# A change to a kernel

A Trainium2 kernel in raw Bass. Each change is traced through the code before it is run; then its result is given, and at the end why.

## The inputs

From the reference program:

~~~python
D_MODEL = 1024
BATCH = 1
SEQ = 1024
DEPTH = 2
N_MIXERS = 2
N_ATTN_LAYERS = (DEPTH + 1) // 2
N_MLSTM_LAYERS = DEPTH // 2
ATTN_HEADS = 16
ATTN_HEAD_DIM = D_MODEL // ATTN_HEADS
DILATION_PATTERNS = ((128, 1), (512, 4), (2048, 16))
N_GROUPS = len(DILATION_PATTERNS)
ATTN_GROUP_WIDTH = ATTN_HEADS * ATTN_HEAD_DIM
ATTN_IN_WIDTH = 3 * N_GROUPS * ATTN_GROUP_WIDTH
REL_BUCKETS = 32
REL_MAX_DISTANCE = 2048
MLSTM_HEADS = 4
MLSTM_V_DIM = D_MODEL // MLSTM_HEADS
MLSTM_QK_DIM = MLSTM_V_DIM // 2
MLSTM_CHUNK = 64
CONV_WIDTH = 4
MLSTM_QK_WIDTH = 2 * MLSTM_HEADS * MLSTM_QK_DIM
MLSTM_VW = MLSTM_HEADS * MLSTM_V_DIM
MLSTM_IN_WIDTH = MLSTM_QK_WIDTH + MLSTM_VW + D_MODEL + 2 * MLSTM_HEADS
D_FF = 4 * D_MODEL
EPS = 1e-6
kernel_name = "hybrid_dilated_attn_mlstm_trunk"
_drawn_inputs = setup_inputs
def setup_inputs(seed: int = 0) -> dict:
    key = jax.random.key(seed)
    ks = jax.random.split(key, 20)
    f32 = jnp.float32
    res_scale = (2.0 * DEPTH) ** -0.5
    nrm = lambda k, shape, sc: jax.random.normal(k, shape, f32) * sc
    f_bias = jnp.linspace(3.0, 6.0, MLSTM_HEADS, dtype=f32)
    gate_bias = jnp.concatenate([
        nrm(ks[9], (N_MLSTM_LAYERS, MLSTM_HEADS), 0.1),
        f_bias[None] + nrm(ks[10], (N_MLSTM_LAYERS, MLSTM_HEADS), 0.1)], axis=-1)
    return {
        "x": nrm(ks[0], (BATCH, SEQ, D_MODEL), 1.0),
        "mixer_norm": 1.0 + nrm(ks[1], (DEPTH, D_MODEL), 0.02),
        "mlp_norm": 1.0 + nrm(ks[2], (DEPTH, D_MODEL), 0.02),
        "rel_bias": nrm(ks[3], (REL_BUCKETS, N_GROUPS, ATTN_HEADS), 0.5),
        "attn_w_in": nrm(ks[4], (N_ATTN_LAYERS, D_MODEL, ATTN_IN_WIDTH), D_MODEL ** -0.5),
        "attn_q_gain": 1.0 + nrm(ks[5], (N_ATTN_LAYERS, N_GROUPS, ATTN_HEAD_DIM), 0.02),
        "attn_k_gain": 1.0 + nrm(ks[6], (N_ATTN_LAYERS, N_GROUPS, ATTN_HEAD_DIM), 0.02),
        "attn_w_out": nrm(ks[7], (N_ATTN_LAYERS, ATTN_GROUP_WIDTH, D_MODEL), ATTN_GROUP_WIDTH ** -0.5 * res_scale),
        "mlstm_w_in": nrm(ks[8], (N_MLSTM_LAYERS, D_MODEL, MLSTM_IN_WIDTH), D_MODEL ** -0.5),
        "mlstm_gate_bias": gate_bias,
        "mlstm_conv_w": nrm(ks[11], (N_MLSTM_LAYERS, CONV_WIDTH, MLSTM_QK_WIDTH), CONV_WIDTH ** -0.5),
        "mlstm_conv_b": nrm(ks[12], (N_MLSTM_LAYERS, MLSTM_QK_WIDTH), 0.02),
        "mlstm_out_gain": 1.0 + nrm(ks[13], (N_MLSTM_LAYERS, MLSTM_HEADS, MLSTM_V_DIM), 0.02),
        "mlstm_w_out": nrm(ks[14], (N_MLSTM_LAYERS, MLSTM_VW, D_MODEL), MLSTM_VW ** -0.5 * res_scale),
        "mlp_w_in": nrm(ks[15], (DEPTH, D_MODEL, D_FF), D_MODEL ** -0.5),
        "mlp_w_out": nrm(ks[16], (DEPTH, D_FF, D_MODEL), D_FF ** -0.5 * res_scale),
    }
def setup_inputs(seed=0):
    import zlib
    import numpy as np
    out = dict(_drawn_inputs(seed))
    spreads = {}
    factors = {'mixer_norm': 7.587,
     'mlp_norm': 3.364,
     'attn_q_gain': 8.0,
     'attn_k_gain': 8.0,
     'mlstm_conv_b': 200.0,
     'mlstm_out_gain': 186.36}
    for name, (base, spread) in spreads.items():
        noise = np.random.default_rng([zlib.crc32(name.encode()), seed]).standard_normal(out[name].shape)
        drawn = base * np.exp(spread * noise) if base else spread * noise
        out[name] = __import__('jax').numpy.asarray(drawn.astype(out[name].dtype))
    for name, factor in factors.items():
        out[name] = (out[name] * factor).astype(out[name].dtype)
    return out
~~~

## The kernel

This version passes the check below. Parts that the changes do not touch are left out, as marked.

~~~python
import math
from contextlib import ExitStack, contextmanager
import numpy as np
import concourse.bass as bass
from concourse import mybir
F32 = mybir.dt.float32
F32R = mybir.dt.float32r
ALU = mybir.AluOpType
ACT = mybir.ActivationFunctionType
AX = mybir.AxisListType
P = 128
DM = 1024
SEQ = 1024
KT = DM // P
TT = SEQ // P
HALF = 512
EPS = 1e-6
GROUPS = ((128, 1), (512, 4), (2048, 16))
NG = len(GROUPS)
HEADS = 16
HD = DM // HEADS
PAIRS = HEADS // 2
SECTIONS = PAIRS * NG
# ... lines 24 to 48 left out
def split_matmul(pe, out, a_hi, a_lo, b_hi, b_lo, first, last):
    pe.matmul(out, a_hi, b_hi, start=first, stop=False)
    pe.matmul(out, a_hi, b_lo, start=False, stop=False)
    return pe.matmul(out, a_lo, b_hi, start=False, stop=last)
def perm_view(ap, g, width):
    if g == 0:
        return ap
    return ap.rearrange("p (i r) -> p r i", r=GROUPS[g][1])
def perm_dest(buf, g, t0, width):
    if g == 0:
        return buf[:, t0:t0 + width]
    d = GROUPS[g][1]
    if g == 1:
        n, i0 = t0 // HALF, (t0 % HALF) // d
        return buf.rearrange("p (r n i) -> p r n i", r=d, n=2)[:, :, n, i0:i0 + width // d]
    return buf.rearrange("p (r i) -> p r i", r=d)[:, :, t0 // d:(t0 + width) // d]
# ... lines 65 to 79 left out
    def sem(name):
        made.append(nc.alloc_semaphore(name=prefix + name))
        return made[-1]
# ... lines 83 to 89 left out
        self.x_tiles, self.total, self.ring, self.wait_final = x_tiles, total, ring, wait_final
        self.squared, self.accumulated = sem("squared"), sem("accumulated")
    def square(self, act, n):
        for half in range(2):
# ... lines 94 to 100 left out
        for half in range(2):
# ... lines 102 to 111 left out
        self.x_tiles, self.rstd, self.ones, self.ring, self.banks = x_tiles, total, ones, ring, banks
        self.hT_hi, self.hT_lo, self.gain_dram = hT_hi, hT_lo, gain_dram
# ... lines 114 to 132 left out
    def wait_all(self, eng):
        eng.wait_ge(self.even_lo, KT)
        eng.wait_ge(self.odd_lo, KT)
# ... lines 136 to 172 left out
        sb = lambda n, s, d=F32: ctx.enter_context(nc.sbuf_tensor(n, s, d))
        sem = ctx.enter_context(phase_semaphores(nc, "const_"))
# ... lines 175 to 177 left out
        ps = ctx.enter_context(nc.psum_tensor("bias_ps", [HEADS, NG, HALF], F32))
# ... lines 179 to 220 left out
    for st in range(LAST_SUPER + 1):
        for j in range(TT):
            step(st, j)
# ... lines 224 to 235 stand in the diff
        sb = lambda n, s, d=F32: ctx.enter_context(nc.sbuf_tensor(n, s, d))
        ps = lambda n, s: ctx.enter_context(nc.psum_tensor(n, s, F32))
        sem = ctx.enter_context(phase_semaphores(nc, "at_"))
        W3 = 3 * P
        raw = sb("raw", [P, 4, W3])
        w_hi = sb("w_hi", [P, 2, KT, W3], F32R)
        w_lo = sb("w_lo", [P, 2, KT, W3], F32R)
        gains = sb("gains", [P, 2, NG])
        qk_hi = sb("qk_hi", [P, 2, 2, SEQ], F32R)
        qk_lo = sb("qk_lo", [P, 2, 2, SEQ], F32R)
        v_hi = sb("v_hi", [P, 3, P], F32R)
        v_lo = sb("v_lo", [P, 3, P], F32R)
        sq = sb("sq", [P, 2 * P])
        qkn = sb("qkn", [P, 2, 2 * P])
        ss = sb("ss", [P, 4])
        var = sb("var", [P, 4])
        rs = sb("rs", [P, 4])
        held = sb("held", [P, 1])
        minus_half = sb("minus_half", [P, 4])
        bias = [sb(f"bias{g}", [P, 2, 2 * P if g < 2 else P]) for g in range(NG)]
        pT_hi = sb("pT_hi", [P, 2, 2 * P], F32R)
        pT_lo = sb("pT_lo", [P, 2, 2 * P], F32R)
# ... lines 258 to 266 stand in the diff
        grown = sb("grown", [64, NG, 2, 16])
        part = sb("part", [64, NG, 2, 16])
# ... lines 269 to 291 stand in the diff
        compact_in = [sem(f"compact_in{g}") for g in range(2)]
        merge, diff_done, grown_done, share_done = sem("merge"), sem("diff_done"), sem("grown_done"), sem("share_done")
        share_out, wbc_in = sem("share_out"), [sem(f"wbc_in{i}") for i in range(2)]
        y_step, y_out = sem("y_step"), sem("y_out")
        set_done, half_set = sem("set_done"), sem("half_set")
        norm = NormInput(nc, ctx, "attn", sem, buffers.x_tiles, total, norm_gain, ones,
                         [ring[:], qkn[:].rearrange("p a c -> p (a c)"), bias[1][:].rearrange("p h k -> p (h k)")], [ps_p, ps_o], hT_hi, hT_lo)
        block = ctx.enter_context(nc.Block())
        def has_unit(st, j, back):
            return TT <= TT * st + j - back < TT * (SECTIONS + 1)
# ... lines 302 to 307 stand in the diff
        def _(sp):
            norm.load(sp)
            sp.dma_start(gains[0:HD, 0, :], q_gain).then_inc(gains_in, 16)
            sp.dma_start(gains[HD:P, 0, :], q_gain).then_inc(gains_in, 16)
            sp.dma_start(gains[0:HD, 1, :], k_gain).then_inc(gains_in, 16)
            sp.dma_start(gains[HD:P, 1, :], k_gain).then_inc(gains_in, 16)
            for n in range(TT + 4):
                if n >= 4:
                    sp.wait_ge(w_lo_done, n - 3)
                sp.dma_start(raw[:, n % 4], wqkv[n]).then_inc(raw_in[n % 4], 16)
# ... lines 318 to 323 stand in the diff
                if j == 2 and st < SECTIONS:
                    g, pair = st % NG, st // NG
                    if st >= NG:
                        sp.wait_ge(neg_done, TT * N - 2 * TT)
                    if st == 1:
                        norm.wait_all(sp)
# ... lines 330 to 364 left out
                if j == 0 and st >= 5 and (st - 5) % NG == 0:
                    pair = (st - 5) // NG
# ... lines 367 to 370 left out
                if j == 5 and st >= 5 and (st - 5) % NG == 0:
                    pair, par = (st - 5) // NG, ((st - 5) // NG) % 2
                    sp.wait_ge(y_step, 5 * pair + 5)
                    sp.dma_start(yT_dram[pair], o_raw[0][:, par, :]).then_inc(y_out, 16)
            run_supersteps(step)
            sp.wait_ge(y_out, 16 * PAIRS)
        @block.tensor
        def _(pe):
            def step(st, j):
                N = st
# ... lines 381 to 471 stand in the diff
        def _(act):
            def hi_part(n, slot, par, k):
                act.copy(w_hi[:, par, k, :], raw[:, slot, :]).then_inc(w_hi_done, 1)
            act.wait_ge(set_done, 2)
            norm.roots(act)
            for k in range(KT):
                act.wait_ge(raw_in[k % 4], 16 * (k // 4 + 1))
# ... lines 479 to 481 left out
            norm.wait_all(act)
            def step(st, j):
                N = st
# ... lines 485 to 537 stand in the diff
                        b0 = 0 if has_prev(sec % NG, u) else 1
# ... lines 539 to 563 stand in the diff
            dve.memset(bias[2][64:P, :, 64:P], MASKED).then_inc(set_done, 1)
            dve.wait_ge(gains_in, 64)
            dve.tensor_scalar(gains[:, 0, :], gains[:, 0, :], HD ** -0.5, None, ALU.mult).then_inc(set_done, 1)
            def step(st, j):
# ... lines 568 to 602 stand in the diff
                        b0 = 0 if has_prev(sec % NG, u) else 1
# ... lines 604 to 643 stand in the diff
                    base = 10 * pair
                    if j == 1:
                        dve.wait_ge(exp_done, TT * st - TT)
# ... lines 647 to 705 left out
        def _(pool):
            def lo_part(slot, par, k):
                pool.tensor_tensor(w_lo[:, par, k, :], raw[:, slot, :], w_hi[:, par, k, :].bitcast(F32),
                                   ALU.subtract).then_inc(w_lo_done, 1)
            pool.memset(minus_half[:], -0.5).then_inc(half_set, 1)
            for k in range(KT):
                pool.wait_ge(w_hi_done, k + 1)
                lo_part(k % 4, 0, k)
                if k % 4 == 3:
                    norm.odd_low(pool, k // 4)
            pool.wait_ge(half_set, 1)
# ... lines 717 to 725 stand in the diff
                        pool.wait_ge(qkn_done, T)
                    pool.tensor_tensor(rs[:], var[:], minus_half[:], ALU.pow).then_inc(rs_done, 1)
            run_supersteps(step)
class WeightStream:
    RAW = 2
    def __init__(self, nc, ctx, sem, name, pieces, done_at):
        self.pieces, self.done_at = pieces, done_at
        self.raw = ctx.enter_context(nc.sbuf_tensor(f"{name}_raw", [P, self.RAW, DM], F32))
        self.hi = ctx.enter_context(nc.sbuf_tensor(f"{name}_w_hi", [P, 2, DM], F32R))
        self.lo = ctx.enter_context(nc.sbuf_tensor(f"{name}_w_lo", [P, 2, DM], F32R))
        self.raw_in = [sem(f"raw_in{i}") for i in range(self.RAW)]
# ... lines 737 to 749 left out
    def low(self, pool, n):
        pool.wait_ge(self.hi_done, n + 1)
        pool.tensor_tensor(self.lo[:, n % 2, :], self.raw[:, n % self.RAW, :], self.hi[:, n % 2, :].bitcast(F32),
                           ALU.subtract).then_inc(self.lo_done, 1)
    def ready(self, pe, n):
        pe.wait_ge(self.lo_done, n + 1)
    def block(self, n, k):
        cols = slice(k * P, (k + 1) * P)
        return self.hi[:, n % 2, cols], self.lo[:, n % 2, cols]
    def row(self, n, kk):
# ... lines 760 to 765 stand in the diff
VW = DV + 1
OG_SLOTS = 6
def half_cols(half):
    return slice(half * HALF, (half + 1) * HALF)
class Mixer:
    def __init__(self, nc, ctx, qk, v1, gates, og_dram, gate_w, conv_w, conv_b):
# ... lines 772 to 778 stand in the diff
        self.g_lo = sb("g_lo", [P, KT, 2 * MH], F32R)
        self.cw = sb("cw", [P, QK_PIECES, CONV])
        self.cb = sb("cb", [P, QK_PIECES])
# ... lines 782 to 786 left out
    sb = lambda n, s, d=F32: ctx.enter_context(nc.sbuf_tensor(f"{name}_{n}", s, d))
    return (sb("hid_hi", [P, KT, SEQ], F32R), sb("hid_lo", [P, KT, SEQ], F32R), sb("positive", [P, 2, HALF]),
            sb("squared", [P, HALF]), sb("squares", [P, 2, HALF]))
# ... lines 790 to 792 left out
        sb = lambda n, s, d=F32: ctx.enter_context(nc.sbuf_tensor(f"{name}_{n}", s, d))
        sem = ctx.enter_context(phase_semaphores(nc, f"{name}_"))
# ... lines 795 to 846 left out
        hid_hi, hid_lo, positive, squared, squares = hid
# ... lines 848 to 851 left out
        ps = [ctx.enter_context(nc.psum_tensor(f"{name}_ps{i}", [P, HALF], F32)) for i in range(8)]
# ... lines 853 to 1217 left out
def mlstm_cell_phase(nc, ones, ident, gates, gate_bias, qk, v1, og_dram, yT):
    with ExitStack() as ctx:
        sb = lambda n, s, d=F32: ctx.enter_context(nc.sbuf_tensor(f"mc_{n}", s, d))
        psum = lambda n, s: ctx.enter_context(nc.psum_tensor(f"mc_{n}", s, F32))
        sem = ctx.enter_context(phase_semaphores(nc, "mc_"))
# ... lines 1223 to 1245 left out
        W = sb("W", [P, MH, P])
# ... lines 1247 to 1258 left out
        ps_s = psum("ps_s", [P, HALF])
# ... lines 1260 to 1269 left out
        E_done, scored, k_turned, W_done, W_turned = sem("E_done"), sem("scored"), sem("k_turned"), sem("W_done"), sem("W_turned")
        WT_done, kw_done, within, from_state, grown = sem("WT_done"), sem("kw_done"), sem("within"), sem("from_state"), sem("grown")
# ... lines 1272 to 1463 left out
            def outputs(c):
                dve.wait_ge(tail, 5 * c + 5)
                dve.wait_ge(og_in[c % 2], 16 * (c // 2 + 1))
                if c >= 1:
                    dve.wait_ge(y_turned, 2 * c)
                for h in range(MH):
                    dve.scalar_tensor_tensor(y[:, h * DV:(h + 1) * DV], num[:, c % 2, h, 0:DV], factor[:, h:h + 1],
                                             og[:, c % 2, h * DV:(h + 1) * DV], ALU.mult, ALU.mult).then_inc(y_done, 1)
# ... lines 1472 to 1503 left out
            def scores(c):
                cols = slice(c * P, (c + 1) * P)
                if c >= 1:
                    pe.wait_ge(W_done, c)
                for h in range(MH):
                    mm = pe.matmul(ps_s[:, h * P:(h + 1) * P], qk[:, h, cols], qk[:, MH + h, cols], start=True, stop=True)
                mm.then_inc(scored, 1)
                if c >= 1:
                    pe.wait_ge(kw_done, c)
                for h in range(MH):
                    mm = pe.transpose(ps_k[:, h * P:(h + 1) * P], qk[:, MH + h, cols], ident[:])
                mm.then_inc(k_turned, 1)
# ... lines 1516 to 1563 left out
def split_hidden(nc, name):
    with nc.sbuf_tensor(f"{name}_hT_hi", [P, KT, SEQ], F32R) as hi, nc.sbuf_tensor(f"{name}_hT_lo", [P, KT, SEQ], F32R) as lo:
        yield hi, lo
def trunk(nc, xT_in, mixer_gain, mlp_gain, rel_bias, onehot, wqkv, q_gain, k_gain, attn_wo, qk_pieces, vo_pieces,
          gate_w, gate_bias, conv_w, conv_b, out_gain, mlstm_wo, w1, w2, out):
    bias_dram = nc.dram_tensor("bias_dram", [NG, HEADS, BIAS_LEN], F32, kind="Internal").ap()
    yT_dram = nc.dram_tensor("yT_dram", [PAIRS, P, SEQ], F32, kind="Internal").ap()
    og_dram = nc.dram_tensor("og_dram", [TT, P, DM], F32, kind="Internal").ap()
# ... lines 1572 to 1577 stand in the diff
            hT_hi, hT_lo = first.enter_context(split_hidden(nc, "attn"))
            constants_phase(nc, ones, ident, rel_bias, onehot, bias_dram, xT_in, buffers.x_tiles, total)
            attention_phase(nc, ones, ident, buffers, total, mixer_gain[0], hT_hi, hT_lo, wqkv, q_gain, k_gain, bias_dram, yT_dram)
        xT = ctx.enter_context(nc.sbuf_tensor("xT", [P, KT, SEQ], F32, side="right"))
        with ExitStack() as cell:
            gates = cell.enter_context(nc.sbuf_tensor("mlstm_gates", [P, TT, 2 * MH], F32))
            with ExitStack() as dense:
                rstd = dense.enter_context(nc.sbuf_tensor("first_rstd", [P, SEQ], F32, side="right"))
                hT_lo = dense.enter_context(nc.sbuf_tensor("first_hT_lo", [P, KT, SEQ], F32R, side="right"))
                hT_hi = dense.enter_context(nc.sbuf_tensor("first_hT_hi", [P, KT, SEQ], F32R, side="right"))
                with ExitStack() as early:
                    hid = hidden_buffers(nc, early, "first")
                qk = cell.enter_context(nc.sbuf_tensor("mlstm_qk", [P, QK_PIECES, SEQ], F32))
# ... lines 1591 to 1597 left out
            mlstm_cell_phase(nc, ones, ident, gates, gate_bias, qk, v1, og_dram, yT)
        yT_scope.close()
# ... lines 1600 to 1605 stand in the diff
def stationary_pieces(w):
    return np.ascontiguousarray(w.reshape(KT, P, KT, P).transpose(2, 1, 0, 3)).reshape(KT, P, DM)
# ... lines 1608 to 1643 left out
~~~

## The check

Each version is built for the chip and then run in the instruction-level simulator with its race detector on. The run must end, and the outputs must be finite and agree with the reference within bounds. A version can fail by a data race, a semaphore race, a deadlock, NaN or inf, wrong values, a read of memory that it has not written, or a refusal by the build. The simulator fills memory that was never written with NaN and refuses most reads of bytes that still belong to an earlier tile.

## Change 1, to the kernel above

~~~diff
--- before.py
+++ after.py
@@ -224,12 +224,12 @@
 class AttentionBuffers:
     def __init__(self, nc, ctx):
         sb = lambda n, s: ctx.enter_context(nc.sbuf_tensor(n, s, F32))
-        self.vT = sb("vT", [P, 2, SEQ])
+        self.v_raw = sb("v_raw", [P, 2, SEQ])
         self.o_g0 = sb("o_g0", [P, 2, SEQ])
         self.o_g2 = sb("o_g2", [P, 1, SEQ])
         self.w_bc = sb("w_bc", [P, 2, SEQ])
         self.prob = sb("prob", [P, 2, 2, 2 * P])
-        self.x_tiles = [b[:, i, :] for b in (self.vT, self.o_g0, self.w_bc) for i in range(2)]
+        self.x_tiles = [b[:, i, :] for b in (self.v_raw, self.o_g0, self.w_bc) for i in range(2)]
         self.x_tiles += [self.o_g2[:, 0, :], self.prob[:].rearrange("p a h k -> p (a h k)")]
 def attention_phase(nc, ones, ident, buffers, total, norm_gain, hT_hi, hT_lo, wqkv, q_gain, k_gain, bias_dram, yT_dram):
     with ExitStack() as ctx:
@@ -258,9 +258,11 @@
         stat = sb("stat", [P, 2, 4 * TT])
         neg_max = sb("neg_max", [P, 2, 2 * TT])
         stat_rows = sb("stat_rows", [4 * TT, P])
-        vT, w_bc, prob = buffers.vT, buffers.w_bc, buffers.prob
+        w_bc, prob = buffers.w_bc, buffers.prob
+        v_raw = buffers.v_raw[:].rearrange("p s (u c) -> p s u c", c=P)
         o_raw = [buffers.o_g0, total[:].rearrange("p (o t) -> p o t", o=1), buffers.o_g2]
         ring = sb("ring", [P, HALF])
+        v_out = ring[:, 0:2 * P].rearrange("p (s c) -> p s c", c=P)
         compact = sb("compact", [64, NG, 2, 2, 16])
         top = sb("top", [64, 2, 16])
         diff = sb("diff", [64, NG, 2, 16])
@@ -269,23 +271,24 @@
         den = sb("den", [64, 2, 16])
         share = sb("share", [64, NG, 2, 16])
         ps_qk = [ps(f"ps_qk{i}", [P, HALF]) for i in range(2)]
-        ps_v = ps("ps_v", [P, HALF])
         ps_t = ps("ps_t", [P, HALF])
         ps_s = [ps(f"ps_s{h}", [P, HALF]) for h in range(2)]
         ps_p = ps("ps_p", [P, HALF])
         ps_o = ps("ps_o", [P, HALF])
         stat_dram = nc.dram_tensor("stat_dram", [NG, 2, 2, SEQ], F32, kind="Internal").ap()
+        v_dram = nc.dram_tensor("v_dram", [2, SEQ, P], F32, kind="Internal").ap()
         share_dram = nc.dram_tensor("share_dram", [NG, 2, SEQ], F32, kind="Internal").ap()
         raw_in = [sem(f"raw_in{i}") for i in range(4)]
         gains_in = sem("gains_in")
         bias_in = [sem(f"bias_in{g}") for g in range(NG)]
         w_hi_done, w_lo_done = sem("w_hi_done"), sem("w_lo_done")
-        qk_mm, v_mm, turned = sem("qk_mm"), sem("v_mm"), sem("turned")
+        qk_mm, turned = sem("qk_mm"), sem("turned")
         scored, p_turned, pv_done = sem("scored"), sem("p_turned"), sem("pv_done")
         squared, reduced, rs_done, qkn_done = sem("squared"), sem("reduced"), sem("rs_done"), sem("qkn_done")
         var_done = sem("var_done")
         turn_hi, turn_lo = sem("turn_hi"), sem("turn_lo")
-        vT_done = sem("vT_done")
+        v_kept, v_stored, v_in = sem("v_kept"), [sem(f"v_stored{i}") for i in range(2)], [sem(f"v_in{i}") for i in range(2)]
+        v_hi_done, v_lo_done = sem("v_hi_done"), sem("v_lo_done")
         maxed, neg_done, exp_done = sem("maxed"), sem("neg_done"), sem("exp_done")
         p_hi_done, p_lo_done, o_done = sem("p_hi_done"), sem("p_lo_done"), sem("o_done")
         rows_done, rows_out = sem("rows_done"), sem("rows_out")
@@ -302,6 +305,23 @@
         def unit(st, j, back):
             sec, u = divmod(TT * (st - 1) + j - back, TT)
             return sec, u
+        def v_loads(sec):
+            return 64 * (sec // NG) + (16, 32, 64)[sec % NG]
+        def unit_order(sec, half):
+            rows = v_dram[sec % 2, half * HALF:(half + 1) * HALF]
+            if sec % NG == 0:
+                return [(v_raw[:, sec % 2, 4 * half:4 * half + 4, :], rows.rearrange("(u p) c -> p u c", p=P))]
+            if sec % NG == 1:
+                dest = v_raw[:, sec % 2].rearrange("p (r n) c -> p r n c", n=2)[:, :, half, :]
+                return [(dest, rows.rearrange("(i r) c -> i r c", r=4))]
+            src = rows.rearrange("(i u b) c -> b i u c", b=2, u=TT)
+            return [(v_raw[64 * b + 32 * half:64 * b + 32 * half + 32, sec % 2], src[b]) for b in range(2)]
+        def halves_needed(sec, u):
+            if sec % NG == 0:
+                return {0: [0], 4: [1]}.get(u, [])
+            if sec % NG == 1:
+                return {0: [0], 1: [1]}.get(u, [])
+            return [0, 1] if u == 0 else []
         def has_prev(g, u):
             return u > 0 if g == 0 else (u % 2 == 1 if g == 1 else False)
         @block.sync
@@ -318,6 +338,22 @@
             def step(st, j):
                 N = st
                 T = TT * N + j
+                if 1 <= T <= TT * SECTIONS:
+                    sec, t = divmod(T - 1, TT)
+                    if sec >= 2 and t == 0:
+                        for half in range(2):
+                            sp.wait_ge(v_in[half], v_loads(sec - 2))
+                    sp.wait_ge(v_kept, T)
+                    sp.dma_start(v_dram[sec % 2, t * P:(t + 1) * P, :], v_out[:, t % 2, :]).then_inc(v_stored[t % 2], 16)
+                    if t % 4 == 3:
+                        if sec == 0:
+                            norm.wait_all(sp)
+                        if sec >= 2:
+                            sp.wait_ge(v_lo_done, TT * (sec - 1))
+                        for slot in range(2):
+                            sp.wait_ge(v_stored[slot], 16 * (T // 2))
+                        for dest, src in unit_order(sec, t // 4):
+                            sp.dma_start(dest, src).then_inc(v_in[t // 4], 16)
                 if TT * st + j + 12 < TT * SECTIONS:
                     sp.wait_ge(w_lo_done, T + 9)
                     sp.dma_start(raw[:, j % 4], wqkv[T + 12]).then_inc(raw_in[j % 4], 16)
@@ -381,91 +417,98 @@
                 T = TT * N + j
                 U = T - TT
                 par = st % 2
-                if st < SECTIONS:
-                    if st >= 1 or j >= 2:
+                def products(ks):
+                    if st >= SECTIONS:
+                        return
+                    if T >= 2 and ks[0] == 0:
                         pe.wait_ge(qkn_done, T - 1)
-                    for k in range(KT):
+                        pe.wait_ge(v_kept, T - 1)
+                    for k in ks:
                         if st == 0 and j % 4 == 0:
                             norm.wait_tile(pe, j // 4, k)
                         if j == 0:
                             pe.wait_ge(w_hi_done, TT * N + k + 1)
                             pe.wait_ge(w_lo_done, TT * N + k + 1)
-                        mm = split_matmul(pe, ps_qk[j % 2][:, 0:2 * P],
+                        mm = split_matmul(pe, ps_qk[j % 2][:, 0:W3],
                                           hT_hi[:, k, j * P:(j + 1) * P], hT_lo[:, k, j * P:(j + 1) * P],
-                                          w_hi[:, par, k, 0:2 * P], w_lo[:, par, k, 0:2 * P], k == 0, k == KT - 1)
-                    mm.then_inc(qk_mm, 1)
-                if (st >= 1 or j >= 1) and st <= SECTIONS:
-                    if TT * st + j >= 2:
+                                          w_hi[:, par, k, :], w_lo[:, par, k, :], k == 0, k == KT - 1)
+                    if ks[-1] == KT - 1:
+                        mm.then_inc(qk_mm, 1)
+                def turn_tiles():
+                    rows = j == 1 and st >= 2 and (st - 2) % NG < 2
+                    tile = 1 <= T <= TT * SECTIONS
+                    if not (rows or tile):
+                        return
+                    if T >= 2:
                         pe.wait_ge(turn_hi, T - 1)
                         pe.wait_ge(turn_lo, T - 1)
-                    if TT * st + j - 1 < TT * SECTIONS:
+                    if tile:
                         pe.wait_ge(qkn_done, T)
                         for a in range(2):
                             mm = pe.transpose(ps_t[:, a * P:(a + 1) * P], qkn[:, (j - 1) % 2, a * P:(a + 1) * P], ident[:])
-                    if st >= 1:
-                        if j == 0:
-                            pe.wait_ge(vT_done, 2 * N)
-                        mm = pe.transpose(ps_t[:, 2 * P:3 * P], vT[:, (st - 1) % 2, j * P:(j + 1) * P], ident[:])
-                    if j == 1 and st >= 2 and (st - 2) % NG < 2:
+                    if rows:
                         pe.wait_ge(exp_done, U - 1)
                         pe.wait_ge(neg_done, U - 1)
                         mm = pe.transpose(ps_t[0:4 * TT, 3 * P:4 * P], stat[:, (st - 2) % 2, :], ident[:])
                     mm.then_inc(turned, 1)
-                if has_unit(st, j, 1):
-                    sec, u = unit(st, j, 1)
-                    g = sec % NG
-                    pe.wait_ge(exp_done, U)
+                def weigh_values():
                     if has_unit(st, j, 2):
+                        sec, u = unit(st, j, 2)
+                        g = sec % NG
+                        whole = TT * sec + u
                         pe.wait_ge(p_hi_done, U - 1)
                         pe.wait_ge(p_lo_done, U - 1)
-                    for h in range(2):
-                        for b in range(0 if has_prev(g, u) else 1, 2):
-                            c = (2 * b + h) * P
-                            mm = pe.transpose(ps_p[:, c:c + P], prob[:, u % 2, h, b * P:(b + 1) * P], ident[:])
-                    mm.then_inc(p_turned, 1)
-                if st < SECTIONS:
-                    half = j // 4
-                    if j == 0 and st >= 1:
-                        pe.wait_ge(vT_done, 2 * N)
-                    if j == 4:
-                        pe.wait_ge(vT_done, 2 * N + 1)
-                    for k in range(2 * (j % 4), 2 * (j % 4) + 2):
-                        mm = split_matmul(pe, ps_v[:], w_hi[:, par, k, 2 * P:3 * P], w_lo[:, par, k, 2 * P:3 * P],
-                                          hT_hi[:, k, half * HALF:(half + 1) * HALF],
-                                          hT_lo[:, k, half * HALF:(half + 1) * HALF], k == 0, k == KT - 1)
-                    if j % 4 == 3:
-                        mm.then_inc(v_mm, 1)
-                if has_unit(st, j, 0):
-                    sec, u = unit(st, j, 0)
-                    g, sp_ = sec % NG, sec % 2
-                    if j == 0:
-                        pe.wait_ge(turn_hi, T)
-                        pe.wait_ge(turn_lo, T)
+                        pe.wait_ge(v_hi_done, U - 1)
+                        pe.wait_ge(v_lo_done, U - 1)
+                        if has_unit(st, j, 3):
+                            pe.wait_ge(o_done, U - 2)
+                        first = 0 if has_prev(g, u) else 1
+                        for b in range(first, 2):
+                            slot = (whole - 1 + b) % 3
+                            mm = split_matmul(pe, ps_o[:, 0:2 * P], v_hi[:, slot, :], v_lo[:, slot, :],
+                                              pT_hi[:, b, :], pT_lo[:, b, :], b == first, b == 1)
+                        mm.then_inc(pv_done, 1)
+                def turn_probabilities():
                     if has_unit(st, j, 1):
+                        sec, u = unit(st, j, 1)
+                        g = sec % NG
                         pe.wait_ge(exp_done, U)
-                    k0 = (u - 1) * P if has_prev(g, u) else u * P
-                    c0 = 0 if has_prev(g, u) else P
-                    for h in range(2):
-                        rows = slice(HD * h, HD * h + HD)
-                        mm = split_matmul(pe, ps_s[h][:, c0:2 * P],
-                                          qk_hi[rows, sp_, 0, u * P:(u + 1) * P], qk_lo[rows, sp_, 0, u * P:(u + 1) * P],
-                                          qk_hi[rows, sp_, 1, k0:(u + 1) * P], qk_lo[rows, sp_, 1, k0:(u + 1) * P],
-                                          True, True)
-                    mm.then_inc(scored, 1)
-                if has_unit(st, j, 1):
-                    sec, u = unit(st, j, 1)
-                    g = sec % NG
-                    whole = TT * sec + u
-                    pe.wait_ge(p_hi_done, U)
-                    pe.wait_ge(p_lo_done, U)
-                    if has_unit(st, j, 2):
-                        pe.wait_ge(o_done, U - 1)
-                    first = 0 if has_prev(g, u) else 1
-                    for b in range(first, 2):
-                        slot = (whole - 1 + b) % 3
-                        mm = split_matmul(pe, ps_o[:, 0:2 * P], v_hi[:, slot, :], v_lo[:, slot, :],
-                                          pT_hi[:, b, :], pT_lo[:, b, :], b == first, b == 1)
-                    mm.then_inc(pv_done, 1)
+                        if has_unit(st, j, 2):
+                            pe.wait_ge(p_hi_done, U - 1)
+                            pe.wait_ge(p_lo_done, U - 1)
+                        for h in range(2):
+                            for b in range(0 if has_prev(g, u) else 1, 2):
+                                c = (2 * b + h) * P
+                                mm = pe.transpose(ps_p[:, c:c + P], prob[:, u % 2, h, b * P:(b + 1) * P], ident[:])
+                        mm.then_inc(p_turned, 1)
+                def scores():
+                    if has_unit(st, j, 0):
+                        sec, u = unit(st, j, 0)
+                        g, sp_ = sec % NG, sec % 2
+                        if j == 0:
+                            pe.wait_ge(turn_hi, T)
+                            pe.wait_ge(turn_lo, T)
+                        if has_unit(st, j, 1):
+                            pe.wait_ge(exp_done, U)
+                        k0 = (u - 1) * P if has_prev(g, u) else u * P
+                        c0 = 0 if has_prev(g, u) else P
+                        for h in range(2):
+                            rows = slice(HD * h, HD * h + HD)
+                            mm = split_matmul(pe, ps_s[h][:, c0:2 * P],
+                                              qk_hi[rows, sp_, 0, u * P:(u + 1) * P], qk_lo[rows, sp_, 0, u * P:(u + 1) * P],
+                                              qk_hi[rows, sp_, 1, k0:(u + 1) * P], qk_lo[rows, sp_, 1, k0:(u + 1) * P],
+                                              True, True)
+                        mm.then_inc(scored, 1)
+                if st == 0:
+                    products(range(KT))
+                    turn_tiles()
+                else:
+                    products(range(KT // 2))
+                    turn_tiles()
+                    weigh_values()
+                    products(range(KT // 2, KT))
+                    turn_probabilities()
+                    scores()
             norm.sums(pe)
             run_supersteps(step)
         @block.scalar
@@ -485,53 +528,64 @@
                 T = TT * N + j
                 U = T - TT
                 par = st % 2
-                if j == 0 and 1 <= st <= SECTIONS:
-                    act.wait_ge(v_mm, 2 * N)
-                    g, vp = (st - 1) % NG, (st - 1) % 2
-                    act.copy(perm_dest(vT[:, vp, :], g, HALF, HALF), perm_view(ps_v[:], g, HALF)).then_inc(vT_done, 1)
-                if j == 4 and st < SECTIONS:
-                    act.wait_ge(v_mm, 2 * N + 1)
-                    g = st % NG
-                    act.copy(perm_dest(vT[:, par, :], g, 0, HALF), perm_view(ps_v[:], g, HALF)).then_inc(vT_done, 1)
-                if has_unit(st, j, 1):
-                    sec, u = unit(st, j, 1)
-                    g, sp_ = sec % NG, sec % 2
-                    act.wait_ge(neg_done, U)
-                    if has_unit(st, j, 3):
-                        act.wait_ge(p_turned, U - 2)
-                    c0 = 0 if has_prev(g, u) else P
-                    for h in range(2):
-                        a = act.activation(prob[:, u % 2, h, c0:2 * P], ps_s[h][:, c0:2 * P], ACT.Exp,
-                                           bias=neg_max[:, sp_, h * TT + u:h * TT + u + 1],
-                                           accum_out=stat[:, sp_, (2 + h) * TT + u:(2 + h) * TT + u + 1])
-                    a.then_inc(exp_done, 1)
-                if has_unit(st, j, 2):
-                    sec, u = unit(st, j, 2)
-                    g = sec % NG
-                    act.wait_ge(pv_done, U - 1)
-                    if u == 0:
-                        pair_st = sec // NG
-                        if g == 0 and pair_st >= 2:
-                            act.wait_ge(y_out, 16 * (pair_st) - 16)
-                        if g >= 1 and pair_st >= 1:
-                            act.wait_ge(y_step, 5 * (pair_st) - 5 + 2 * g)
-                    ob = o_raw[g][:, (sec // NG) % 2 if g == 0 else 0, :]
-                    act.copy(ob[0:HD, u * P:(u + 1) * P], ps_o[0:HD, 0:P])
-                    act.copy(ob[HD:P, u * P:(u + 1) * P], ps_o[HD:P, P:2 * P]).then_inc(o_done, 1)
-                if j == 3 and st >= 4 and (st - 4) % NG == 0:
-                    act.wait_ge(diff_done, (st - 4) // NG + 1)
-                    act.activation(grown[:], diff[:], ACT.Exp).then_inc(grown_done, 1)
-                if st + 1 < SECTIONS:
-                    if j == 0 and st >= 1:
-                        act.wait_ge(qk_mm, TT * N)
-                        act.wait_ge(v_mm, 2 * N)
-                    act.wait_ge(raw_in[j % 4], 32 * N + 16 * (3 + j // 4))
-                    hi_part(T, j % 4, (st + 1) % 2, j)
-                if st < SECTIONS:
-                    act.wait_ge(qk_mm, T + 1)
-                    if TT * st + j >= 1:
-                        act.wait_ge(reduced, T)
-                    act.activation(sq[:], ps_qk[j % 2][:, 0:2 * P], ACT.Square).then_inc(squared, 1)
+                def exponentials():
+                    if has_unit(st, j, 1):
+                        sec, u = unit(st, j, 1)
+                        g, sp_ = sec % NG, sec % 2
+                        act.wait_ge(neg_done, U)
+                        if has_unit(st, j, 3):
+                            act.wait_ge(p_turned, U - 2)
+                        c0 = 0 if has_prev(g, u) else P
+                        for h in range(2):
+                            a = act.activation(prob[:, u % 2, h, c0:2 * P], ps_s[h][:, c0:2 * P], ACT.Exp,
+                                               bias=neg_max[:, sp_, h * TT + u:h * TT + u + 1],
+                                               accum_out=stat[:, sp_, (2 + h) * TT + u:(2 + h) * TT + u + 1])
+                        a.then_inc(exp_done, 1)
+                def turned_tiles():
+                    if 1 <= T <= TT * SECTIONS:
+                        act.wait_ge(turned, T)
+                        sec, t = divmod(T - 1, TT)
+                        g = sec % NG
+                        for a in range(2):
+                            ins = act.activation(perm_dest(qk_hi[:, sec % 2, a, :], g, t * P, P),
+                                                 perm_view(ps_t[:, a * P:(a + 1) * P], g, P), ACT.Copy,
+                                                 scale=gains[:, a, g:g + 1])
+                        ins.then_inc(turn_hi, 1)
+                def outputs():
+                    if has_unit(st, j, 2):
+                        sec, u = unit(st, j, 2)
+                        g = sec % NG
+                        act.wait_ge(pv_done, U - 1)
+                        if u == 0:
+                            pair = sec // NG
+                            if g == 0 and pair >= 2:
+                                act.wait_ge(y_out, 16 * pair - 16)
+                            if g >= 1 and pair >= 1:
+                                act.wait_ge(y_step, 5 * pair - 5 + 2 * g)
+                        ob = o_raw[g][:, (sec // NG) % 2 if g == 0 else 0, :]
+                        act.copy(ob[0:HD, u * P:(u + 1) * P], ps_o[0:HD, 0:P])
+                        act.copy(ob[HD:P, u * P:(u + 1) * P], ps_o[HD:P, P:2 * P]).then_inc(o_done, 1)
+                def unit_values():
+                    if has_unit(st, j, 1):
+                        sec, u = unit(st, j, 1)
+                        for half in halves_needed(sec, u):
+                            act.wait_ge(v_in[half], v_loads(sec))
+                        act.copy(v_hi[:, (U - 1) % 3, :], v_raw[:, sec % 2, u, :]).then_inc(v_hi_done, 1)
+                def weights():
+                    if st + 1 < SECTIONS:
+                        if j == 0 and st >= 1:
+                            act.wait_ge(qk_mm, TT * N)
+                        act.wait_ge(raw_in[j % 4], 32 * N + 16 * (3 + j // 4))
+                        hi_part(T, j % 4, (st + 1) % 2, j)
+                def squares_and_values():
+                    if st < SECTIONS:
+                        act.wait_ge(qk_mm, T + 1)
+                        if T >= 1:
+                            act.wait_ge(reduced, T)
+                        act.activation(sq[:], ps_qk[j % 2][:, 0:2 * P], ACT.Square).then_inc(squared, 1)
+                        if T >= 2:
+                            act.wait_ge(v_stored[j % 2], 16 * (T // 2))
+                        act.copy(v_out[:, j % 2, :], ps_qk[j % 2][:, 2 * P:W3]).then_inc(v_kept, 1)
                 def turned_probabilities():
                     if has_unit(st, j, 1):
                         sec, u = unit(st, j, 1)
@@ -539,25 +593,21 @@
                         act.wait_ge(p_turned, U)
                         act.copy(pT_hi[:, b0:2, :],
                                  ps_p[:].rearrange("p (b c) -> p b c", b=2)[:, b0:2, :]).then_inc(p_hi_done, 1)
-                def turned_tiles():
-                    if (st >= 1 or j >= 1) and st <= SECTIONS:
-                        act.wait_ge(turned, T)
-                        if TT * st + j - 1 < TT * SECTIONS:
-                            sec, t = divmod(TT * st + j - 1, TT)
-                            g = sec % NG
-                            for a in range(2):
-                                ins = act.activation(perm_dest(qk_hi[:, sec % 2, a, :], g, t * P, P),
-                                                     perm_view(ps_t[:, a * P:(a + 1) * P], g, P), ACT.Copy,
-                                                     scale=gains[:, a, g:g + 1])
-                        if st >= 1:
-                            ins = act.copy(v_hi[:, (TT * (st - 1) + j) % 3, :], ps_t[:, 2 * P:3 * P])
-                        ins.then_inc(turn_hi, 1)
-                if j == 0:
+                if st == 0:
+                    weights()
+                    squares_and_values()
                     turned_tiles()
-                    turned_probabilities()
-                else:
-                    turned_probabilities()
-                    turned_tiles()
+                    return
+                exponentials()
+                turned_tiles()
+                outputs()
+                unit_values()
+                if j == 3 and st >= 4 and (st - 4) % NG == 0:
+                    act.wait_ge(diff_done, (st - 4) // NG + 1)
+                    act.activation(grown[:], diff[:], ACT.Exp).then_inc(grown_done, 1)
+                weights()
+                squares_and_values()
+                turned_probabilities()
             run_supersteps(step)
         @block.vector
         def _(dve):
@@ -568,35 +618,52 @@
                 N = st
                 T = TT * N + j
                 U = T - TT
-                if has_unit(st, j, 1):
-                    sec, u = unit(st, j, 1)
-                    g, sp_ = sec % NG, sec % 2
-                    n = 2 * P if has_prev(g, u) else P
-                    if u == 0:
-                        per = 16 if g < 2 else 32
-                        dve.wait_ge(bias_in[g], per * (sec // NG) + per)
-                    dve.wait_ge(scored, U)
-                    dve.memset(held[:], 0.0)
-                    for h in range(2):
-                        width = 2 * P if g < 2 else P
-                        rev = bass.AP(bias[g][:].tensor, h * width + n - 1, [[2 * width, P], [-1, n]])
-                        s = ps_s[h][:, 2 * P - n:2 * P]
-                        dve.tensor_tensor_reduce(s, s, rev, 1.0, -3.0e38, ALU.add, ALU.max,
-                                                 stat[:, sp_, h * TT + u:h * TT + u + 1]).then_inc(maxed, 1)
-                    dve.wait_ge(maxed, 2 * U)
-                    dve.tensor_scalar(neg_max[:, sp_, u:2 * TT:TT], stat[:, sp_, u:2 * TT:TT], -1.0, None,
-                                      ALU.mult).then_inc(neg_done, 1)
-                merge_step(st, j)
-                if st < SECTIONS:
-                    dve.wait_ge(squared, T + 1)
-                    if TT * st + j >= 1:
-                        dve.wait_ge(var_done, T)
-                    dve.tensor_reduce(ss[:], sq[:].rearrange("p (h e) -> p h e", e=HD), AX.X, ALU.add)\
-                        .then_inc(reduced, 1)
-                    dve.wait_ge(reduced, T + 1)
-                    if TT * st + j >= 1:
-                        dve.wait_ge(rs_done, T)
-                    dve.tensor_scalar(var[:], ss[:], 1.0 / HD, EPS, ALU.mult, ALU.add).then_inc(var_done, 1)
+                def maxima():
+                    if has_unit(st, j, 1):
+                        sec, u = unit(st, j, 1)
+                        g, sp_ = sec % NG, sec % 2
+                        n = 2 * P if has_prev(g, u) else P
+                        if u == 0:
+                            per = 16 if g < 2 else 32
+                            dve.wait_ge(bias_in[g], per * (sec // NG) + per)
+                        dve.wait_ge(scored, U)
+                        dve.memset(held[:], 0.0)
+                        for h in range(2):
+                            width = 2 * P if g < 2 else P
+                            rev = bass.AP(bias[g][:].tensor, h * width + n - 1, [[2 * width, P], [-1, n]])
+                            s = ps_s[h][:, 2 * P - n:2 * P]
+                            dve.tensor_tensor_reduce(s, s, rev, 1.0, -3.0e38, ALU.add, ALU.max,
+                                                     stat[:, sp_, h * TT + u:h * TT + u + 1]).then_inc(maxed, 1)
+                        dve.wait_ge(maxed, 2 * U)
+                        dve.tensor_scalar(neg_max[:, sp_, u:2 * TT:TT], stat[:, sp_, u:2 * TT:TT], -1.0, None,
+                                          ALU.mult).then_inc(neg_done, 1)
+                def turned_tiles():
+                    if j == 1 and st >= 2 and (st - 2) % NG < 2:
+                        dve.wait_ge(turned, T)
+                        if st >= 3:
+                            dve.wait_ge(rows_out, 16 * (2 * ((st - 2) // NG) + (st - 2) % NG))
+                        dve.tensor_copy(stat_rows[:], ps_t[0:4 * TT, 3 * P:4 * P]).then_inc(rows_done, 1)
+                    if 1 <= T <= TT * SECTIONS:
+                        dve.wait_ge(turn_hi, T)
+                        sec, t = divmod(T - 1, TT)
+                        g = sec % NG
+                        for a in range(2):
+                            ins = dve.scalar_tensor_tensor(
+                                perm_dest(qk_lo[:, sec % 2, a, :], g, t * P, P),
+                                perm_view(ps_t[:, a * P:(a + 1) * P], g, P), gains[:, a, g:g + 1],
+                                perm_dest(qk_hi[:, sec % 2, a, :].bitcast(F32), g, t * P, P), ALU.mult, ALU.subtract)
+                        ins.then_inc(turn_lo, 1)
+                def variances():
+                    if st < SECTIONS:
+                        dve.wait_ge(squared, T + 1)
+                        if T >= 1:
+                            dve.wait_ge(var_done, T)
+                        dve.tensor_reduce(ss[:], sq[:].rearrange("p (h e) -> p h e", e=HD), AX.X, ALU.add)\
+                            .then_inc(reduced, 1)
+                        dve.wait_ge(reduced, T + 1)
+                        if T >= 1:
+                            dve.wait_ge(rs_done, T)
+                        dve.tensor_scalar(var[:], ss[:], 1.0 / HD, EPS, ALU.mult, ALU.add).then_inc(var_done, 1)
                 def turned_probabilities():
                     if has_unit(st, j, 1):
                         sec, u = unit(st, j, 1)
@@ -604,40 +671,26 @@
                         dve.wait_ge(p_hi_done, U)
                         dve.tensor_tensor(pT_lo[:, b0:2, :], ps_p[:].rearrange("p (b c) -> p b c", b=2)[:, b0:2, :],
                                           pT_hi[:, b0:2, :].bitcast(F32), ALU.subtract).then_inc(p_lo_done, 1)
-                def turned_tiles():
-                    if (st >= 1 or j >= 1) and st <= SECTIONS:
-                        dve.wait_ge(turn_hi, T)
-                        if j == 1 and st >= 2 and (st - 2) % NG < 2:
-                            if st >= 3:
-                                dve.wait_ge(rows_out, 16 * (2 * ((st - 2) // NG) + (st - 2) % NG))
-                            dve.tensor_copy(stat_rows[:], ps_t[0:4 * TT, 3 * P:4 * P]).then_inc(rows_done, 1)
-                        if TT * st + j - 1 < TT * SECTIONS:
-                            sec, t = divmod(TT * st + j - 1, TT)
-                            g = sec % NG
-                            for a in range(2):
-                                ins = dve.scalar_tensor_tensor(
-                                    perm_dest(qk_lo[:, sec % 2, a, :], g, t * P, P),
-                                    perm_view(ps_t[:, a * P:(a + 1) * P], g, P), gains[:, a, g:g + 1],
-                                    perm_dest(qk_hi[:, sec % 2, a, :].bitcast(F32), g, t * P, P), ALU.mult, ALU.subtract)
-                        if st >= 1:
-                            slot = (TT * (st - 1) + j) % 3
-                            ins = dve.tensor_tensor(v_lo[:, slot, :], ps_t[:, 2 * P:3 * P], v_hi[:, slot, :].bitcast(F32),
-                                                    ALU.subtract)
-                        ins.then_inc(turn_lo, 1)
-                if j == 0:
+                def normalise():
+                    if st < SECTIONS:
+                        dve.wait_ge(rs_done, T + 1)
+                        if T >= 2:
+                            dve.wait_ge(turned, T - 1)
+                        dve.tensor_tensor(qkn[:, j % 2, :].rearrange("p (h e) -> p h e", e=HD),
+                                          ps_qk[j % 2][:, 0:2 * P].rearrange("p (h e) -> p h e", e=HD),
+                                          rs[:].rearrange("p (h o) -> p h o", o=1).to_broadcast([P, 4, HD]), ALU.mult)\
+                            .then_inc(qkn_done, 1)
+                if st == 0:
+                    variances()
                     turned_tiles()
-                    turned_probabilities()
-                else:
-                    turned_probabilities()
-                    turned_tiles()
-                if st < SECTIONS:
-                    dve.wait_ge(rs_done, T + 1)
-                    if TT * st + j >= 2:
-                        dve.wait_ge(turned, T - 1)
-                    dve.tensor_tensor(qkn[:, j % 2, :].rearrange("p (h e) -> p h e", e=HD),
-                                      ps_qk[j % 2][:, 0:2 * P].rearrange("p (h e) -> p h e", e=HD),
-                                      rs[:].rearrange("p (h o) -> p h o", o=1).to_broadcast([P, 4, HD]), ALU.mult)\
-                        .then_inc(qkn_done, 1)
+                    normalise()
+                    return
+                maxima()
+                turned_tiles()
+                merge_step(st, j)
+                variances()
+                turned_probabilities()
+                normalise()
             def merge_step(st, j):
                 if st >= 4 and (st - 4) % NG == 0:
                     pair = (st - 4) // NG
@@ -717,9 +770,16 @@
             def step(st, j):
                 N = st
                 T = TT * N + j
+                U = T - TT
                 if st + 1 < SECTIONS:
                     pool.wait_ge(w_hi_done, T + TT + 1)
                     lo_part(j % 4, (st + 1) % 2, j)
+                if has_unit(st, j, 1):
+                    sec, u = unit(st, j, 1)
+                    slot = (U - 1) % 3
+                    pool.wait_ge(v_hi_done, U)
+                    pool.tensor_tensor(v_lo[:, slot, :], v_raw[:, sec % 2, u, :], v_hi[:, slot, :].bitcast(F32),
+                                       ALU.subtract).then_inc(v_lo_done, 1)
                 if st < SECTIONS:
                     pool.wait_ge(var_done, T + 1)
                     if TT * st + j >= 1:
@@ -760,6 +820,8 @@
         cols = slice(kk * HALF, (kk + 1) * HALF)
         return self.hi[:, n % 2, cols], self.lo[:, n % 2, cols]
 CONV = 4
+LINE_PAD = 24
+PAD_COLS = SEQ + 56
 QK_PIECES = 2 * MH
 VO_CHUNKS = 4
 VO_PIECES = 4 * VO_CHUNKS
@@ -772,7 +834,7 @@
         sb = lambda n, s, d=F32: ctx.enter_context(nc.sbuf_tensor(f"mi_{n}", s, d))
         self.qk, self.v1, self.gates, self.og_dram = qk, v1, gates, og_dram
         self.gate_w, self.conv_w, self.conv_b = gate_w, conv_w, conv_b
-        self.padded = sb("padded", [P, 2, CONV - 1 + SEQ])
+        self.padded = sb("padded", [P, 2, PAD_COLS])
         self.sig = sb("sig", [P, 2, HALF])
         self.g_raw = sb("g_raw", [P, KT, 2 * MH])
         self.g_hi = sb("g_hi", [P, KT, 2 * MH], F32R)
@@ -1572,6 +1634,7 @@
     with ExitStack() as ctx:
         ones = ctx.enter_context(nc.sbuf_tensor("ones", [P, P], F32))
         ident = ctx.enter_context(nc.sbuf_tensor("ident", [P, P], F32))
+        ctx.enter_context(nc.sbuf_tensor("line_pad", [P, LINE_PAD], F32, side="right"))
         total = ctx.enter_context(nc.sbuf_tensor("total", [P, SEQ], F32, side="right"))
         with ExitStack() as first:
             buffers = AttentionBuffers(nc, first)
@@ -1600,6 +1663,7 @@
         hT_lo = ctx.enter_context(nc.sbuf_tensor("second_hT_lo", [P, KT, SEQ], F32R, side="right"))
         hT_hi = ctx.enter_context(nc.sbuf_tensor("second_hT_hi", [P, KT, SEQ], F32R, side="right"))
         rstd = ctx.enter_context(nc.sbuf_tensor("second_rstd", [P, SEQ], F32, side="right"))
+        ctx.enter_context(nc.sbuf_tensor("second_lead", [P, 64], F32))
         hid = hidden_buffers(nc, ctx, "second")
         dense_block(nc, "second", xT, total, rstd, ones, ident, hT_hi, hT_lo, hid, mlstm_wo, yT, None, out_gain, None,
                     w1[1], w2[1], mlp_gain[1], None, [], None, out)
~~~

### Trace

**1. Hunks in order.**
- AttentionBuffers: `vT` becomes `v_raw`, same size, still two of the `x_tiles`.
- Attention buffers: `v_out` is two 128-column slots of `ring`. Bank `ps_v` goes and `v_dram` [2, SEQ, P] comes.
- Semaphores: `v_mm` and `vT_done` go. `v_kept`, `v_stored[2]`, `v_in[2]`, `v_hi_done`, `v_lo_done` come.
- Helpers `v_loads`, `unit_order`, `halves_needed`.
- SP: stores V tiles, then loads them in unit order.
- PE: products are 384 wide, the step is reordered, and `turn_tiles` has new conditions.
- ACT and DVE: the work in functions and a new order. V copies are added on ACT, and the `stat_rows` copy waits differently on DVE.
- Pool: makes `v_lo` from `v_raw`.
- Tail: `padded` grows to SEQ+56 columns; `line_pad` and `second_lead` are added.

**2. Product bank.** The output is `ps_qk[j % 2][:, 0:W3]`, 384 fp32 = 1536 bytes, inside one 2 KiB bank. Tile T overwrites tile T-2, after `pe.wait_ge(qkn_done, T - 1)` and `pe.wait_ge(v_kept, T - 1)`. At T=2 both counts are 1, which is tile 0. The group stays open across `turn_tiles` and `weigh_values`, but that work uses `ps_t` and `ps_o`, both different banks. Seven PSUM banks are allocated. Closed.

**3. V store.** Could `v_out` overwrite norm data in `ring`? ACT runs `norm.wait_all(act)` before its steps, which closes that. At T=2, ACT waits for `v_stored[0] >= 16`, tile 0's store; at T=3 for `v_stored[1] >= 16`, tile 1's. SP stores tile T only after `v_kept` T+1, so no later increment can meet either wait. At SP step 4 both slots are awaited at 32, two full stores each; at step 8, at 64. The Trainium skill requires the full multiple of 16 before a dependent DMA, and this gives it.

**4. V loads and permutation.** In group 1, row half*512+4i+r goes to partition i, unit 2r+half, the order `(r n i)` of `perm_dest`. In group 2, row half*512+16i+2u+b goes to partition 64b+32half+i, unit u, which is position (2u+b)*64+token//16. Both match the keys. Loads per half are 1, 1, 2, so the totals are 16, 32, 64, as in `v_loads`.
Can section 2's loads fill section 1's wait for 32? Section 2's half 0 is issued at SP step 20, after `v_kept` 20, from ACT step 19. ACT passed the wait for section 1 at step 17. Half 1 is needed at step 18 and its next load is at SP step 24. For section 3, half 1 is needed at ACT step 37 and the next load on that semaphore is at SP step 40. Closed.

**5. Reuse of `v_raw` and `v_dram`.** At section 2, t=3, SP waits for `v_lo_done >= 8`, all units of section 0. Pool reached each after `v_hi_done`, so ACT's reads are covered too. The first load, at section 0, has `norm.wait_all(sp)`. DRAM slot reuse waits for both `v_in` at `v_loads(sec - 2)`. Closed.

**6. V slots.** ACT writes slot (U-1)%3 after `outputs`, which waited for `pv_done >= U-1`, so unit index U-2 has finished. The slot's old owner, unit U-4, is last read by unit U-3. PE waits for `v_hi_done` and `v_lo_done` at U-1 before it handles unit index U-2. Closed.

**7. Cross-engine order in a middle step.** PE scores at T-1 → DVE `maxima` → `neg_done` U → ACT exponentials → `exp_done` U → PE `turn_probabilities` → ACT, DVE. PE `turn_tiles` precedes this and needs only `qkn_done` T from step T-1. `weigh_values` needs `p_hi_done` and `p_lo_done` U-1, from the end of the preceding step. No cycle appears in the printed lines. The SP lines between the raw loads and the y store are partly left out.

**8. `ps_t` bank reads.** DVE's `stat_rows` copy now waits for `turned` T, where it used to wait for `turn_hi` T. At T=17 ACT reads `ps_t` columns 0:256 after the same `turned` count while DVE reads columns 384:512 on partitions 0-31. Nothing orders the two. Likewise ACT's copy of `ps_qk` columns 256:384 and DVE's `normalise` read of the same bank are unordered after `squared`. The Trainium skill says two engines reading one bank × quadrant at once raise a collision on hardware. No bytes are shared and neither side writes, so this is a possible bank conflict that depends on timing and on whether the check counts two reads. It stays open as a possibility.

**9. `turn_tiles` at the end of the loop.** The removed PE condition was `(st >= 1 or j >= 1) and st <= SECTIONS`, enclosing the stat transpose. The new one is `rows = j == 1 and st >= 2 and (st - 2) % NG < 2`, with no upper bound.
- st=2, j=1: T=17, rows and tile both true, PE waits for `turn_hi >= 16`. Satisfied.
- st=24, j=1: T=193, tile false, rows true ((22)%3=1). PE waits for `turn_hi >= 192` and `turn_lo >= 192`. ACT and DVE give exactly 192, one for each T in 1..192. PE increments `turned` to 193 and DVE's wait for 193 passes.
- st=25, j=1: 23%3=2, rows false.
- st=26, j=1: 24%3=0, rows true. T=209.

Is st=26 run? `LAST_SUPER` is defined in left-out lines, but SP ends with `sp.wait_ge(y_out, 16 * PAIRS)`, eight stores. Pair 7's store is at `st >= 5 and (st - 5) % NG == 0` with (st-5)//3 = 7, so st=26. `run_supersteps` runs every j of it.

**10. What PE meets at T=209.** `if T >= 2: pe.wait_ge(turn_hi, T - 1)` asks for 208. `turn_hi` is incremented only under `if 1 <= T <= TT * SECTIONS`, so it ends at 192; `turn_lo` likewise. PE never passes. DVE at the same step has the same unbounded condition and waits for `turned >= 209`, whose last value is 193. DVE sits there before `merge_step(26, 1)`, so the last merge cannot go on there and pair 7's `y_step` counts stay short. SP's waits for the last store cannot be met. No other printed line raises these semaphores.

**11. Tail buffers.** The additions are 96, 424 and 256 bytes per partition. The readers of `padded` are left out, so nothing can be closed there. No total can be formed.

**12. Weighing.** The wait for `turn_hi >= 208` against a ceiling of 192 fails on every schedule. The read-against-read bank overlap of step 8 would come earlier in time, but it is only possible. The forecast is a hang in superstep 26, where PE and DVE treat a section 24 that does not exist as having statistics to transpose.

Verdict before the run: it deadlocks (chance of passing: 4 in 100).

### Result

The version failed with a data race.

~~~text
PsumBankConflict: PSUM bank conflict (core 0): DVE READ(ps_qk0) and the earlier Activation READ(ps_qk0) both use PSUM bank 0, partitions 0-31, and nothing orders them: the earlier instruction is Activation instruction #45 and engine DVE is only synchronized with Activation instructions through #44.
Prior Instruction I-12287 : ACT TensorCopy out=[dt.float32@ring_set:[[512, 128], [1, 128]]] in=[dt.float32@ps_qk0_set+256:[[512, 128], [1, 128]]]  update:S[at_v_kept]++1
Current Instruction I-16277 : DVE TensorTensor wait:S[at_rs_done]>=1 out=[dt.float32@qkn_set:[[512, 128], [1, 256]]] in=[dt.float32@ps_qk0_set:[[512, 128], [1, 256]], dt.float32@rs_set:[[4, 128], [1, 4], [0, 64]]] op=AluOpType.mult  update:S[at_qkn_done]++1
~~~

## Trying a fix

Step 8: ACT's `v_kept` copy (#45, `ps_qk0_set+256`) and DVE's `normalise`, waiting only for `rs_done` 1, both read bank 0 at T=0. `normalise` needs `v_kept` T+1. Its `ps_t` twin needs `turn_hi`. Steps 9 and 10: both `rows` conditions need `st <= SECTIONS`.

~~~diff
--- before.py
+++ after.py
@@ -436,5 +436,5 @@
                         mm.then_inc(qk_mm, 1)
                 def turn_tiles():
-                    rows = j == 1 and st >= 2 and (st - 2) % NG < 2
+                    rows = j == 1 and 2 <= st <= SECTIONS and (st - 2) % NG < 2
                     tile = 1 <= T <= TT * SECTIONS
                     if not (rows or tile):
@@ -639,6 +639,7 @@
                                           ALU.mult).then_inc(neg_done, 1)
                 def turned_tiles():
-                    if j == 1 and st >= 2 and (st - 2) % NG < 2:
+                    if j == 1 and 2 <= st <= SECTIONS and (st - 2) % NG < 2:
                         dve.wait_ge(turned, T)
+                        dve.wait_ge(turn_hi, min(T, TT * SECTIONS))
                         if st >= 3:
                             dve.wait_ge(rows_out, 16 * (2 * ((st - 2) // NG) + (st - 2) % NG))
@@ -675,4 +676,5 @@
                     if st < SECTIONS:
                         dve.wait_ge(rs_done, T + 1)
+                        dve.wait_ge(v_kept, T + 1)
                         if T >= 2:
                             dve.wait_ge(turned, T - 1)
~~~

ACT raises `v_kept` T+1 without needing `normalise` T, so the new wait orders both reads and closes no cycle in printed lines. `turn_hi` T needs only `neg_done` U, given earlier by DVE; at T=193 the count is capped at 192. Superstep 26 no longer asks for 208. The remaining risk is a second fault in left-out SP waits, the norm's use of `ring`, or the tail buffers' space and layout. A pass is likely. Chance of passing: 80 in 100.

The patched version passed the check.

The run confirms that the three hunks together pass the check; no hunk was run alone, and the patched version was not run on a chip. The patch cures the fault. One overlap it gives up is that of the V copy with `normalise` at T = 0 and T = 8, which the rule forbids; at T = 1 to 7 DVE's wait for `turn_hi` T, and from T = 9 its wait for `p_hi_done` U, already puts the V copy first. Copying V before the square in `squares_and_values` would order the `ps_qk` reads too. In the forecast, "needs only `neg_done` U" is false: ACT's `turned_tiles` also has `act.wait_ge(turned, T)`, and `exponentials` may wait for `p_turned`.

## Why change 1 failed

The deciding rule is in the PSUM page of the Trainium skill: two engines may not access one bank and quadrant at once, even when both read. Before the change V had its own bank, `ps_v`, and the square was ACT's only read of `ps_qk`.

On hardware the outputs can be wrong if the reads overlap: the page reports `PSUM_COLLISION` and wrong data for colliding readers. Whether they overlap was not run.

The trace in hindsight. Step 8 found the reported pair but left it open as dependent on timing, and step 12 ranked it below the hang. The printed waits already showed that the missing order was certain at T = 0, and the cited page counts read against read. Step 2 closed the product bank after checking only PE's overwrites and the other banks, never its two readers. Step 8's claim that the `ps_qk` reads are unordered holds only for T = 0 and T = 8: at T = 1 to 7 DVE's `turned_tiles` waits for `turn_hi` T before `normalise`, from T = 9 its `turned_probabilities` waits for `p_hi_done` U before `normalise`, and in these steps ACT raises that count after its V copy. Step 7's "needs only `qkn_done` T" is false too: `turn_tiles` also waits for `turn_hi` and `turn_lo` T-1, and for `exp_done` and `neg_done` U-1 when it turns the statistics. Those counts come from the preceding step, so its finding of no cycle is not affected.

The `stat_rows` pair in step 8 is a further unordered read. The patched version restores the wait for `turn_hi` there; at T = 193 ACT has no tile to turn, and the capped count of 192 is all that exists.

The hang of steps 9 and 10 holds by arithmetic at T = 209, if superstep 26 runs, as the last store implies. It comes far later, and no run reached it. The patched version bounds both conditions with `st <= SECTIONS`, so it lacks the hang. Step 10 also tied the last merge to `merge_step(26, 1)`. The one printed condition of `merge_step` on the superstep that precedes `pair` is `(st - 4) % NG == 0`, which picks superstep 25 for pair 7. The lines that raise `y_step` are not printed, so that link is neither shown nor refuted. PE's wait suffices alone.

To carry over. When a change adds or moves an access to a PSUM bank that another engine also uses, trace the order of every pair of accesses by two engines in one quadrant back to the exact instruction that signals it, and count disjoint columns and read against read as a conflict if nothing orders them. A missing order at the first tile outranks a certain hang near the end of the loop.
